# A change to a kernel

A Trainium2 kernel in Tile for eight cores. Each change is traced through the code before it is run; then its result is given, and at the end why.

## The inputs

From the reference program:

~~~python
D_MODEL = 2048
BATCH = 1
SEQ = 512
DEPTH = 1
CHUNK = 64
HEAD_DIM = 128
N_HEADS_SB = 8
N_HEADS_FOX = 8
W_SB = N_HEADS_SB * HEAD_DIM
W_FOX = N_HEADS_FOX * HEAD_DIM
MIX_WIDTH = W_SB + W_FOX
IN_COLS = 3 * W_SB + 3 * W_FOX + N_HEADS_FOX
D_FF = 4 * D_MODEL
Q_BLOCK = 128
EPS = 1e-6
kernel_name = "hybrid_stickbreaking_fox_block"
_drawn_inputs = setup_float32
def setup_float32(seed: int = 0) -> dict:
    key = jax.random.key(0)
    ks = jax.random.split(key, 12)
    f32 = jnp.float32
    x = jax.random.normal(ks[0], (BATCH, SEQ, D_MODEL), f32)
    g_attn = 1.0 + 0.05 * jax.random.normal(ks[1], (DEPTH, D_MODEL), f32)
    w_in = jax.random.normal(ks[2], (DEPTH, D_MODEL, IN_COLS), f32) * D_MODEL ** -0.5
    b_f = jax.random.uniform(ks[3], (DEPTH, N_HEADS_FOX), f32, 1.0, 4.0)
    g_out_sb = 1.0 + 0.05 * jax.random.normal(ks[4], (DEPTH, W_SB), f32)
    g_out_fox = 1.0 + 0.05 * jax.random.normal(ks[5], (DEPTH, W_FOX), f32)
    w_out = jax.random.normal(ks[6], (DEPTH, MIX_WIDTH, D_MODEL), f32) * MIX_WIDTH ** -0.5
    g_mlp = 1.0 + 0.05 * jax.random.normal(ks[7], (DEPTH, D_MODEL), f32)
    w_up = jax.random.normal(ks[8], (DEPTH, D_MODEL, D_FF), f32) * D_MODEL ** -0.5
    w_down = jax.random.normal(ks[9], (DEPTH, D_FF, D_MODEL), f32) * D_FF ** -0.5
    g_final = 1.0 + 0.05 * jax.random.normal(ks[10], (D_MODEL,), f32)
    return {"x": x, "g_attn": g_attn, "w_in": w_in, "b_f": b_f,
            "g_out_sb": g_out_sb, "g_out_fox": g_out_fox, "w_out": w_out,
            "g_mlp": g_mlp, "w_up": w_up, "w_down": w_down, "g_final": g_final}
def setup_float32(seed=0):
    import zlib
    import numpy as np
    out = dict(_drawn_inputs(seed))
    spreads = {}
    factors = {}
    for name, (base, spread) in spreads.items():
        noise = np.random.default_rng([zlib.crc32(name.encode()), seed]).standard_normal(out[name].shape)
        drawn = base * np.exp(spread * noise) if base else spread * noise
        out[name] = __import__('jax').numpy.asarray(drawn.astype(out[name].dtype))
    for name, factor in factors.items():
        out[name] = (out[name] * factor).astype(out[name].dtype)
    return out
def setup_inputs():
    return {k: jnp.asarray(v).astype(jnp.bfloat16) for k, v in setup_float32(0).items()}
~~~

## The kernel

This version passes the check below.

~~~python
import numpy as np
from concourse import mybir, bass
BF = mybir.dt.bfloat16
F32 = mybir.dt.float32
ACT = mybir.ActivationFunctionType
OP = mybir.AluOpType
AX = mybir.AxisListType
EPS = 1e-6
SCALE = 128 ** -0.5
BIG = -1.0e30
def input_shard_spec():
    a = ("core_a", "core_b", "hbm")
    return {"w_up": (None, None, a), "w_down": (None, a, None)}
def kernel(tc, ins, outs):
    nc = tc.nc
    x, w_in, w_out = ins["x"], ins["w_in"], ins["w_out"]
    w_up, w_down = ins["w_up"], ins["w_down"]
    out = outs[0]
    G8 = [list(range(8))]
    sp_pid = nc.sync.partition_id()
    tab = np.zeros((128, 16), np.float32)
    for p in range(128):
        tab[p, p % 16] = 1.0
    tab_d = nc.inline_tensor(tab)
    from contextlib import ExitStack
    es = ExitStack()
    with es:
        cp = es.enter_context(tc.sbuf_pool(name="cp", bufs=1))
        wp = es.enter_context(tc.sbuf_pool(name="wp", bufs=1))
        rp = es.enter_context(tc.sbuf_pool(name="rp", bufs=1))
        sp = es.enter_context(tc.sbuf_pool(name="sp", bufs=2))
        pp = es.enter_context(tc.psum_pool(name="pp", bufs=1))
        def ps(shape, dt=F32):
            return pp.tile(shape, dt, tag="mm", name="mm", bufs=2)
        def pz(shape, dt=F32):
            return pp.tile(shape, dt, tag="pz", name="pz", bufs=4)
        def pt_(shape, dt=F32):
            return pp.tile(shape, dt, tag="pt", name="pt", bufs=2)
        nc.scalar.preload_act_table_set("natural_log_exp_and_others")
        es.enter_context(tc.manual_schedule(engines={mybir.EngineType.PE, mybir.EngineType.DVE, mybir.EngineType.Activation, mybir.EngineType.SP}))
        early = tc.sbuf_pool(name="early", bufs=1)
        ep = early.__enter__()
        xr = cp.tile([128, 2048], BF, name="xr")
        nc.sync.dma_start(out=xr[0:64, :],
                          in_=x[0].rearrange("(b c t) d -> b c t d", b=4, c=8)[:, bass.ds(sp_pid, 1)]
                          .rearrange("b o t d -> b (o t) d"))
        xs0 = ep.tile([128, 16, 64], BF, name="xs0")
        def load_w(dst, col, n=128, parts=1, sel=None):
            st = 16 // parts
            for a in range(0, 16, st) if sel is None else (sel * st,):
                nc.sync.dma_start(
                    out=dst[:, a:a + st, :],
                    in_=w_in[0, a * 128:(a + st) * 128, bass.ds(sp_pid * n + col, n)]
                    .rearrange("(k p) c -> p k c", p=128))
        wq_s = ep.tile([128, 16, 128], BF, name="wq_s")
        wk_s = ep.tile([128, 16, 128], BF, name="wk_s")
        wq_f = ep.tile([128, 16, 128], BF, name="wq_f")
        wk_f = ep.tile([128, 16, 128], BF, name="wk_f")
        wvf = ep.tile([128, 16, 129], BF, name="wvf")
        wvs = ep.tile([128, 16, 128], BF, name="wvs")
        grow = cp.tile([50, 128], BF, name="grow")
        nc.scalar.dma_start(out=grow[0:16, :], in_=ins["g_attn"][0].rearrange("(k p) -> k p", p=128))
        nc.scalar.dma_start(out=grow[16:32, :], in_=ins["g_mlp"][0].rearrange("(k p) -> k p", p=128))
        nc.scalar.dma_start(out=grow[34:50, :], in_=ins["g_final"][:].rearrange("(k p) -> k p", p=128))
        load_w(wq_s[:], 0, parts=2)
        load_w(wk_s[:], 1024, parts=2, sel=0)
        tabs = cp.tile([128, 16], F32, name="tabs")
        bfr = cp.tile([128, 1], BF, name="bfr")
        wo = wp.tile([128, 2, 2048], BF, name="wo")
        wu = [wp.tile([128, 16, 256], BF, name=f"wu{c}") for c in range(4)]
        def loads_1():
            load_w(wk_s[:], 1024, parts=2, sel=1)
        def loads_2():
            load_w(wq_f[:], 3072)
            load_w(wvf[:, :, 0:128], 5120)
            nc.sync.dma_start(out=grow[32:33, :], in_=ins["g_out_sb"][0:1, bass.ds(sp_pid * 128, 128)])
            nc.sync.dma_start(out=grow[33:34, :], in_=ins["g_out_fox"][0:1, bass.ds(sp_pid * 128, 128)])
            load_w(wvf[:, :, 128:129], 6144, 1)
            nc.sync.dma_start(out=bfr[:], in_=ins["b_f"][0, bass.ds(sp_pid, 1)].partition_broadcast(128))
            load_w(wk_f[:], 4096)
            load_w(wvs[:], 2048)
            nc.sync.dma_start(out=tabs[:], in_=tab_d[:])
            nc.sync.dma_start(out=wo[:, 0, :], in_=w_out[0, bass.ds(sp_pid * 128, 128), :])
            nc.sync.dma_start(out=wo[:, 1, :], in_=w_out[0, bass.ds(sp_pid * 128 + 1024, 128), :])
            for c in range(4):
                nc.sync.dma_start(out=wu[c][:], in_=w_up[0, :, c * 256:(c + 1) * 256].rearrange("(k p) c -> p k c", p=128))
        wz = cp.tile([128, 512], BF, name="wz")
        nc.vector.memset(wz[:], 0.0)
        nc.vector.memset(xr[64:128, :], 0.0)
        g = nc.gpsimd
        ones = cp.tile([128, 128], BF, name="ones")
        g.memset(ones[:], 1.0)
        ident = cp.tile([128, 128], BF, name="ident")
        g.affine_select(out=ident[:], in_=ones[:], pattern=[[-1, 128]], compare_op=OP.is_equal,
                        fill=0.0, base=0, channel_multiplier=1)
        onesf = cp.tile([128, 128], F32, name="onesf")
        g.memset(onesf[:], 1.0)
        identf = cp.tile([128, 128], F32, name="identf")
        g.affine_select(out=identf[:], in_=onesf[:], pattern=[[-1, 128]], compare_op=OP.is_equal,
                        fill=0.0, base=0, channel_multiplier=1)
        epsb = cp.tile([128, 1], F32, name="epsb")
        g.memset(epsb[:], EPS)
        zer = cp.tile([128, 512], BF, name="zer")
        g.memset(zer[:], 0.0)
        nones = cp.tile([128, 128], BF, name="nones")
        g.memset(nones[:], -1.0)
        ntx = cp.tile([128, 128], BF, name="ntx")
        g.affine_select(out=ntx[:], in_=nones[:], pattern=[[1, 128]], compare_op=OP.is_ge,
                        fill=0.0, base=0, channel_multiplier=-1)
        mq = cp.tile([128, 128], BF, name="mq")
        g.affine_select(out=mq[:], in_=zer[:, 0:128], pattern=[[-1, 128]], compare_op=OP.is_ge,
                        fill=BIG, base=0, channel_multiplier=1)
        negm = cp.tile([128, 2, 256], BF, name="negm")
        g.affine_select(out=negm[:], in_=zer[:].rearrange("p (a b) -> p a b", a=2), pattern=[[-128, 2], [1, 256]],
                        compare_op=OP.is_gt, fill=BIG, base=0, channel_multiplier=-1)
        ntri = cp.tile([128, 128], BF, name="ntri")
        g.affine_select(out=ntri[:], in_=nones[:], pattern=[[-1, 128]], compare_op=OP.is_ge,
                        fill=0.0, base=0, channel_multiplier=1)
        rsel = cp.tile([128, 2, 128], BF, name="rsel")
        for b in range(2):
            g.memset(rsel[:, b, :], 0.0)
            for r in range(b, 4, 2):
                g.affine_select(out=rsel[:, b, :], in_=rsel[:, b, :], pattern=[[0, 128]], compare_op=OP.not_equal,
                                fill=1.0, base=-r, channel_multiplier=1)
        tmask = cp.tile([128, 16], F32, name="tmask")
        g.affine_select(out=tmask[:], in_=onesf[:, 0:16], pattern=[[-8, 16]], compare_op=OP.is_ge,
                        fill=0.0, base=0, channel_multiplier=1)
        g.affine_select(out=tmask[:], in_=tmask[:], pattern=[[8, 16]], compare_op=OP.is_ge,
                        fill=0.0, base=7, channel_multiplier=-1)
        bf32 = cp.tile([128, 1], F32, name="bf32")
        esel = cp.tile([128, 16], BF, name="esel")
        def warm(n, w=512):
            if n:
                p = pt_([128, 512])
                for _ in range(n):
                    nc.tensor.matmul(p[:, 0:w], lhsT=wz[:, 0:128], rhs=wz[:, 0:w], start=True, stop=True)
        warm(7)
        gT = cp.tile([128, 16], F32, name="gT")
        gp = pt_([128, 64], BF)
        nc.tensor.transpose(gp[:, 0:16], grow[0:16, :], ident[0:16, 0:16])
        nc.vector.tensor_copy(gT[:], gp[:, 0:16])
        hh = [rp.tile([128, 2, 8, 16, 16], BF, name=f"hh{h}") for h in range(2)]
        xrT = cp.tile([128, 16, 64], BF, name="xrT")
        def hview(pc):
            return hh[pc // 2][:, pc % 2].rearrange("p r a c -> p r (a c)")
        def hT(k, b0, b1):
            v = hview(k // 4).rearrange("p r (k b t) -> p k b r t", k=4, b=4)[:, k % 4]
            return v[:, b0] if b1 == b0 + 1 else v[:, b0:b1]
        hC = ep.tile([128, 16, 4, 128], BF, name="hC")
        def relayout(pc):
            nc.vector.tensor_copy(
                hC[:, pc * 4:pc * 4 + 4].rearrange("p k b (r t) -> p (k b) r t", r=8),
                hview(pc).rearrange("p r (kb t) -> p kb r t", t=16))
        def norm_x(cc):
            sq = ep.tile([128, 16, 64], BF, name="xsq")
            tmp = ep.tile([128, 16, 64], F32, name="xtmp")
            tp = []
            for a in range(4):
                p = pz([128, 8, 64])
                for k in range(8):
                    kk = (a % 2) * 8 + k
                    nc.tensor.matmul(p[:, k, :], lhsT=xr[:, kk * 128:(kk + 1) * 128], rhs=ident[:, 0:64],
                                     start=(k == 0), stop=True, skip_group_check=True)
                w = slice((a % 2) * 8, (a % 2) * 8 + 8)
                if a < 2:
                    nc.scalar.activation(sq[:, w, :], p[:], ACT.Square)
                else:
                    nc.vector.tensor_tensor(out=tmp[:, w, :], in0=p[:],
                                            in1=gT[:, w].unsqueeze(2).to_broadcast([128, 8, 64]), op=OP.mult)
                    tp.append(p)
            pss = pt_([128, 64])
            for k in range(16):
                nc.tensor.matmul(pss[:], lhsT=ones[:], rhs=sq[:, k, :], start=(k == 0), stop=(k == 15))
            rl = ep.tile([128, 64], F32, name="rl")
            nc.scalar.activation(rl[:], pss[:], ACT.Ln, bias=epsb[:], scale=1.0 / 2048)
            rb = ep.tile([128, 64], F32, name="rb")
            nc.scalar.activation(rb[:], rl[:], ACT.Exp, scale=-0.5)
            for pc in range(4):
                w = slice(pc * 4, pc * 4 + 4)
                nc.vector.tensor_tensor(out=xs0[:, w, :], in0=tmp[:, w, :],
                                        in1=rb[:].unsqueeze(1).to_broadcast([128, 4, 64]), op=OP.mult)
                inc = cc.remote_dma_broadcast_einops(hview(pc), xs0[:, w, :].rearrange("p k f -> p (k f)"),
                                                     remote_sem=cc.sems[8 + pc], repeat="R p f -> S p R f")
                cc.wait_inc(cc.sems[8 + pc], inc, acquire=[hview(pc)])
                if pc == 1:
                    nc.vector.tensor_copy(wk_s[0:1, 8, 0:1], xs0[0:1, 7, 0:1])
                    loads_1()
            nc.vector.tensor_copy(wq_f[0:1, 0, 0:1], xs0[0:1, 15, 0:1])
            loads_2()
            for a in range(2):
                nc.scalar.activation(xrT[:, a * 8:(a + 1) * 8, :], tp[a][:], ACT.Copy)
        gT2 = cp.tile([128, 34], F32, name="gT2")
        def gains2():
            gp2 = pt_([128, 64], BF)
            nc.tensor.transpose(gp2[:, 0:50], grow[:, :], ident[0:50, 0:50])
            nc.vector.tensor_copy(gT2[:], gp2[:, 16:50])
        qs = cp.tile([128, 512], BF, name="qs")
        ks = cp.tile([128, 512], BF, name="ks")
        qf = cp.tile([128, 512], BF, name="qf")
        kf = cp.tile([128, 512], BF, name="kf")
        vs = [cp.tile([128, 128], BF, name=f"vs{i}") for i in range(4)]
        vf = [cp.tile([128, 128], BF, name=f"vf{i}") for i in range(4)]
        fl = [cp.tile([128, 2], F32, name=f"fl{h}") for h in range(2)]
        def qkv_pair():
            pq, pk = ps([128, 512]), ps([128, 512])
            for pc in range(4):
                for p, w in ((pq, wq_s), (pk, wk_s)):
                    for k in range(pc * 4, pc * 4 + 4):
                        nc.tensor.matmul(p[:], lhsT=w[:, k, :], rhs=hT(k, 0, 4), start=(k == 0), stop=(k == 15))
                relayout(pc)
            nc.vector.tensor_scalar(out=qs[:], in0=pq[:], scalar1=SCALE, scalar2=None, op0=OP.mult)
            nc.scalar.activation(ks[:], pk[:], ACT.Copy)
        def qkv_t(dst, w, h, sc, act=False):
            p = ps([128, 256])
            for k in range(16):
                nc.tensor.matmul(p[:], lhsT=w[:, k, :], rhs=hT(k, 2 * h, 2 * h + 2), start=(k == 0), stop=(k == 15))
            o = dst[:, h * 256:(h + 1) * 256]
            if sc:
                nc.vector.tensor_scalar(out=o, in0=p[:], scalar1=SCALE, scalar2=None, op0=OP.mult)
            elif act:
                nc.scalar.activation(o, p[:], ACT.Copy)
            else:
                nc.vector.tensor_copy(o, p[:])
        def qkv_v(i, fox_side):
            h, b = i // 2, i % 2
            n = 129 if fox_side else 128
            w = wvf if fox_side else wvs
            p = ps([128, n])
            for k in range(16):
                nc.tensor.matmul(p[:], lhsT=hC[:, k, i, :], rhs=w[:, k, :], start=(k == 0), stop=(k == 15))
            if fox_side:
                nc.scalar.activation(fl[h][:, b:b + 1], p[:, 128:129], ACT.Identity, bias=bf32[:])
                nc.scalar.activation(vf[i][:], p[:, 0:128], ACT.Copy)
            else:
                nc.vector.tensor_copy(vs[i][:], p[:])
        lfs = []
        crow = [cp.tile([128, 128], BF, name=f"crow{h}") for h in range(2)]
        chls = [cp.tile([128, 128], BF, name=f"chl{h}") for h in range(2)]
        for h in range(2):
            g.memset(chls[h][:], 0.0)
        def gates(h):
            ab = sp.tile([128, 2], F32, tag="g_ab", name="g_ab")
            nc.scalar.activation(ab[:], fl[h][:], ACT.Abs)
            e = sp.tile([128, 2], F32, tag="g_e", name="g_e")
            nc.scalar.activation(e[:], ab[:], ACT.Exp, scale=-1.0)
            l = sp.tile([128, 2], F32, tag="g_l", name="g_l")
            nc.scalar.activation(l[:], e[:], ACT.Ln, bias=1.0)
            yield
            lf = sp.tile([128, 2], F32, tag="g_lf", name="g_lf")
            nc.vector.scalar_tensor_tensor(out=lf[:], in0=fl[h][:], scalar=0.0, in1=l[:], op0=OP.min, op1=OP.subtract)
            hib = cp.tile([128, 2], BF, name=f"lfh{h}")
            nc.vector.tensor_copy(hib[:], lf[:])
            lob = cp.tile([128, 2], BF, name=f"lfl{h}")
            nc.vector.tensor_tensor(out=lob[:], in0=lf[:], in1=hib[:], op=OP.subtract)
            lfs.append((hib, lob))
            yield
            cps = pt_([128, 2])
            for b in range(2):
                i = 2 * h + b
                for j in range(i + 1):
                    for t in range(2):
                        nc.tensor.matmul(cps[:, b:b + 1], lhsT=(ntx if j == i else nones)[:],
                                         rhs=lfs[j // 2][t][:, j % 2:j % 2 + 1], start=(b == 0 and j == 0 and t == 0),
                                         stop=True, skip_group_check=True)
            chl = chls[h]
            nc.vector.tensor_copy(chl[:, 0:2], cps[:])
            nc.vector.tensor_tensor(out=chl[:, 2:4], in0=cps[:], in1=chl[:, 0:2], op=OP.subtract)
            yield
            tp = pt_([128, 128], BF)
            nc.tensor.transpose(tp[:], chl[:], ident[:])
            nc.vector.tensor_copy(crow[h][:], tp[:])
        mixT = cp.tile([128, 4, 2, 128], BF, name="mixT")
        def head_out(h, head, o, rs):
            ss = sp.tile([128, 2], F32, tag="hss", name="hss", bufs=3)
            for b in range(2):
                junk = sp.tile([128, 128], BF, tag="hj", name="hj")
                nc.scalar.activation(junk[:], o[:, b, :], ACT.Square, accum_out=ss[:, b:b + 1],
                                     **({} if rs is None else {"scale": rs[:, b:b + 1]}))
            lnv = sp.tile([128, 2], F32, tag="hln", name="hln", bufs=3)
            nc.scalar.activation(lnv[:], ss[:], ACT.Ln, bias=epsb[:], scale=1.0 / 128)
            r = sp.tile([128, 2], F32, tag="hr", name="hr", bufs=3)
            nc.scalar.activation(r[:], lnv[:], ACT.Exp, scale=-0.5)
            yield
            on = sp.tile([128, 2, 128], BF, tag="on", name="on", bufs=3)
            for b in range(2):
                if rs is None:
                    nc.vector.tensor_scalar(out=on[:, b, :], in0=o[:, b, :], scalar1=r[:, b:b + 1], scalar2=None,
                                            op0=OP.mult)
                else:
                    nc.vector.tensor_scalar(out=on[:, b, :], in0=o[:, b, :], scalar1=r[:, b:b + 1],
                                            scalar2=rs[:, b:b + 1], op0=OP.mult, op1=OP.mult)
            yield
            tp = pt_([128, 2, 128], BF)
            for b in range(2):
                nc.tensor.transpose(tp[:, b, :], on[:, b, :], ident[:])
            nc.vector.tensor_scalar(out=mixT[:, 2 * h:2 * h + 2, head, :], in0=tp[:],
                                    scalar1=gT2[:, 16 + head:17 + head], scalar2=None, op0=OP.mult)
        def sb(h):
            n2 = h + 1
            q = qs[:, h * 256:(h + 1) * 256]
            zp, hi, lo, abt = {}, {}, {}, {}
            for jp in reversed(range(n2)):
                z = pz([128, 2, 256])
                for jj in range(2):
                    j = 2 * jp + jj
                    w = slice(128 if j == 2 * h + 1 else 0, 256)
                    nc.tensor.matmul(z[:, jj, w], lhsT=ks[:, j * 128:(j + 1) * 128], rhs=q[:, w], start=(jj == 0),
                                     stop=True, skip_group_check=True)
                if jp == h:
                    nc.tensor.matmul(z[:, 0, 0:128], lhsT=ident[:], rhs=negm[:, 0, 0:128], start=False, stop=True,
                                     skip_group_check=True)
                    nc.tensor.matmul(z[:, 1, :], lhsT=ident[:], rhs=negm[:, 1, :], start=False, stop=True,
                                     skip_group_check=True)
                zp[jp] = z
            def chain(jp):
                ab = sp.tile([128, 2, 256], F32, tag="ab", name="ab")
                nc.scalar.activation(ab[:], zp[jp][:], ACT.Abs)
                nc.scalar.activation(ab[:], ab[:], ACT.Exp, scale=-1.0)
                nc.scalar.activation(ab[:], ab[:], ACT.Ln, bias=1.0)
                abt[jp] = ab
            def split(jp):
                s = sp.tile([128, 2, 256], F32, tag="spl", name="spl")
                nc.vector.scalar_tensor_tensor(out=s[:], in0=zp[jp][:], scalar=0.0, in1=abt[jp][:], op0=OP.max, op1=OP.add)
                th = sp.tile([128, 2, 256], BF, tag="sphi", name="sphi", bufs=3)
                nc.vector.tensor_copy(th[:], s[:])
                tl = sp.tile([128, 2, 256], BF, tag="splo", name="splo", bufs=3)
                nc.vector.tensor_tensor(out=tl[:], in0=s[:], in1=th[:], op=OP.subtract)
                hi[jp] = th
                lo[jp] = tl
            chain(h)
            yield
            if h:
                chain(0)
            yield
            split(h)
            yield
            if h:
                split(0)
            yield
            aT = {}
            for jp in reversed(range(n2)):
                z = zp[jp]
                for jj in range(2):
                    j = 2 * jp + jj
                    seq = [(jq, t) for jq in range(j, 2 * n2) for t in ((hi, lo) if jq == j else (hi,))]
                    for jq, t in seq:
                        w = slice(128 if jq == 2 * h + 1 else 0, 256)
                        nc.tensor.matmul(z[:, jj, w], lhsT=(ntri[:] if jq == j else nones[:]),
                                         rhs=t[jq // 2][:, jq % 2, w], start=False, stop=True,
                                         skip_group_check=True)
                a = sp.tile([128, 2, 256], BF, tag="aT", name="aT", bufs=3)
                nc.scalar.activation(a[:], z[:], ACT.Exp)
                aT[jp] = a
                if jp:
                    yield
            yield
            o = pt_([128, 2, 128])
            for b in range(2):
                i = 2 * h + b
                for j in range(i + 1):
                    nc.tensor.matmul(o[:, b, :], lhsT=aT[j // 2][:, j % 2, b * 128:(b + 1) * 128], rhs=vs[j][:],
                                     start=(b == 0 and j == 0), stop=True, skip_group_check=True)
            yield from head_out(h, 0, o, None)
        def fox(h):
            nm = sp.tile([128, 2], F32, tag="nm", name="nm")
            p = sp.tile([128, 2, 512], BF, tag="pf", name="pf")
            s = sp.tile([128, 2], F32, tag="psm", name="psm")
            zs = []
            z = None
            for b in range(2):
                i = 2 * h + b
                nk = (i + 1) * 128
                if b == 0 or h:
                    z = pz([128, 512])
                    off = 0
                else:
                    off = 128
                first = off == 0
                zz = z[:, off:off + nk]
                nc.tensor.matmul(zz, lhsT=qf[:, i * 128:(i + 1) * 128], rhs=kf[:, 0:nk], start=first, stop=True,
                                 skip_group_check=True)
                for j in range(i + 1):
                    nc.tensor.matmul(zz[:, j * 128:(j + 1) * 128], lhsT=rsel[:, j % 2, :], rhs=crow[j // 2][:],
                                     start=False, stop=True, skip_group_check=True)
                nc.tensor.matmul(zz[:, i * 128:nk], lhsT=ident[:], rhs=mq[:], start=False, stop=True,
                                 skip_group_check=True)
                zs.append(zz)
            for b in range(2):
                nc.vector.tensor_reduce(out=nm[:, b:b + 1], in_=zs[b], axis=AX.X, op=OP.max, negate=True)
            yield
            for b in range(2):
                nk = (2 * h + b + 1) * 128
                nc.scalar.activation(p[:, b, 0:nk], zs[b], ACT.Exp, bias=nm[:, b:b + 1], accum_out=s[:, b:b + 1])
            yield
            n = 4 * h + 3
            tp = (pz if h else pt_)([128, n, 128], BF)
            idx = [(b, j) for b in range(2) for j in range(2 * h + b + 1)]
            for m, (b, j) in enumerate(idx):
                nc.tensor.transpose(tp[:, m, :], p[:, b, j * 128:(j + 1) * 128], ident[:])
            pT = sp.tile([128, 7, 128], BF, tag="pT", name="pT")
            nc.vector.tensor_copy(pT[:, 0:n, :], tp[:])
            rs = sp.tile([128, 2], F32, tag="prs", name="prs")
            nc.vector.reciprocal(rs[:], s[:])
            yield
            o = (pz if h else pt_)([128, 2, 128])
            for m, (b, j) in enumerate(idx):
                nc.tensor.matmul(o[:, b, :], lhsT=pT[:, m, :], rhs=vf[j][:], start=(m == 0), stop=True,
                                 skip_group_check=True)
            yield from head_out(h, 1, o, rs)
        def fin_gen(gn):
            for _ in gn:
                pass
        rcv = [rp.tile([128, 2048], BF, name=f"rcv{b}") for b in range(4)]
        wT = [cp.tile([128, 16, 16], F32, name=f"wT{b}") for b in range(4)]
        ev2 = [cp.tile([128, 1], F32, name=f"ev2_{b}") for b in range(4)]
        def a2a(cc, sem, dst, src):
            inc = cc.remote_dma_broadcast_einops(dst[:], src[:], remote_sem=sem, rearrange="R (S t) f -> S (R t) f")
            cc.wait_inc(sem, inc, acquire=[dst[:]])
        def outproj(i, hook=None, act=(0, 2)):
            pt = sp.tile([128, 2048], BF, tag="part", name="part", bufs=2)
            for c in range(4):
                p = (ps, pz)[c % 2]([128, 512])
                for hd in range(2):
                    nc.tensor.matmul(p[:], lhsT=mixT[:, i, hd, :], rhs=wo[:, hd, c * 512:(c + 1) * 512],
                                     start=(hd == 0), stop=(hd == 1))
                if c in act:
                    nc.scalar.activation(pt[:, c * 512:(c + 1) * 512], p[:], ACT.Copy)
                else:
                    nc.vector.tensor_copy(pt[:, c * 512:(c + 1) * 512], p[:])
                if hook is not None and c in hook:
                    hook[c]()
            return pt
        def send(cc, i, pt):
            a2a(cc, cc.sems[i], rcv[i], pt)
        w3 = []
        def colsum(sq):
            part = sp.tile([128, 16], F32, tag="cs", name="cs")
            nc.vector.tensor_reduce(out=part[:], in_=sq[:].rearrange("p k t -> p t k"), axis=AX.X, op=OP.add)
            return part
        def pick(gs):
            jk = sp.tile([128, 16], F32, tag="pj", name="pj")
            t = sp.tile([128, 1], F32, tag="pk", name="pk")
            nc.vector.tensor_tensor_reduce(out=jk[:], in0=gs, in1=tmask[:], scale=1.0, scalar=0.0, op0=OP.mult,
                                           op1=OP.add, accum_out=t[:])
            return t
        def bk(t):
            return t.unsqueeze(1).to_broadcast([128, 16, 16])
        def bt(t):
            return t.unsqueeze(2).to_broadcast([128, 16, 16])
        def mid(cc, i):
            h, b = i // 2, i % 2
            y = pz([128, 16, 16])
            if i == 1:
                for k in range(16):
                    nc.tensor.matmul(y[:, k, :], lhsT=xr[:, k * 128:(k + 1) * 128], rhs=ident[:, i * 16:(i + 1) * 16],
                                     start=(k == 0), stop=True, skip_group_check=True)
                yield
            for k in range(16):
                nc.tensor.matmul(y[:, k, :], lhsT=rcv[i][:, k * 128:(k + 1) * 128], rhs=esel[:],
                                 start=(k == 0 and i != 1), stop=True, skip_group_check=True)
            x1 = y if i == 1 else wT[i]
            if i != 1:
                nc.vector.tensor_tensor(out=wT[i][:], in0=y[:], in1=xrT[:, :, i * 16:(i + 1) * 16], op=OP.add)
            xs = sp.tile([128, 16, 16], BF, tag="xs", name="xs")
            nc.vector.tensor_tensor(out=xs[:], in0=x1[:], in1=bt(gT2[:, 0:16]), op=OP.mult)
            inc = cc.remote_dma_broadcast_einops(hh[h][:, b].rearrange("p r k t -> p r (k t)"),
                                                 xs[:].rearrange("p k t -> p (k t)"),
                                                 remote_sem=cc.sems[4 + i], repeat="R p f -> S p R f")
            cc.wait_inc(cc.sems[4 + i], inc, acquire=[hh[h][:, b].rearrange("p r k t -> p r (k t)")])
            sq = sp.tile([128, 16, 16], F32, tag="sqf", name="sqf")
            nc.scalar.activation(sq[:], x1[:], ACT.Square)
            yield
            cs = colsum(sq)
            yield
            gs = pt_([128, 16])
            nc.tensor.matmul(gs[:], lhsT=onesf[:], rhs=cs[:], start=True, stop=True)
            v = sp.tile([128, 16], F32, tag="v2", name="v2")
            nc.vector.tensor_scalar(out=v[:], in0=gs[:], scalar1=1.0 / 2048, scalar2=EPS, op0=OP.mult, op1=OP.add)
            nc.vector.tensor_tensor(out=wT[i][:], in0=x1[:], in1=bk(v[:]), op=OP.mult)
            vp = pick(v[:])
            nc.vector.scalar_tensor_tensor(out=ev2[i][:], in0=vp[:], scalar=EPS, in1=vp[:], op0=OP.mult, op1=OP.mult)
            if i == 3:
                for t in range(2):
                    w3.append(lp.tile([128, 16, 16], BF, name=f"w3_{t}"))
                nc.vector.tensor_copy(w3[0][:], wT[3][:])
                nc.vector.tensor_tensor(out=w3[1][:], in0=wT[3][:], in1=w3[0][:], op=OP.subtract)
        def up(h, u):
            for f in range(8):
                p = ps([128, 256])
                for k in range(16):
                    nc.tensor.matmul(p[:], lhsT=wu[f // 2][:, k, (f % 2) * 128:(f % 2 + 1) * 128],
                                     rhs=hh[h][:, :, :, k, :], start=(k == 0), stop=(k == 15))
                r = sp.tile([128, 256], BF, tag="ur", name="ur", bufs=3)
                nc.scalar.activation(r[:], p[:], ACT.Relu)
                t = lp.tile([128, 256], BF, tag="u", name="u", bufs=12)
                nc.vector.tensor_tensor(out=t[:], in0=r[:], in1=r[:], op=OP.mult)
                u.append(t)
                yield
        def down(cc, i, u, rcv2):
            b = i % 2
            pt = sp.tile([128, 2048], BF, tag="part", name="part", bufs=2)
            for c in range(4):
                p = ps([128, 512])
                for f in range(8):
                    nc.tensor.matmul(p[:], lhsT=u[f][:, b * 128:(b + 1) * 128], rhs=wd[c][:, f, :],
                                     start=(f == 0), stop=(f == 7))
                if c % 2 == 0:
                    nc.scalar.activation(pt[:, c * 512:(c + 1) * 512], p[:], ACT.Copy)
                else:
                    nc.vector.tensor_copy(pt[:, c * 512:(c + 1) * 512], p[:])
            a2a(cc, cc.sems[i], rcv2[i], pt)
        def down_last(cc, i, u, rcv2, hook):
            b = i % 2
            pt = sp.tile([128, 2048], BF, tag="part", name="part", bufs=2)
            def a2a_part(lo, hi, sem):
                inc = cc.remote_dma_broadcast_einops(rcv2[i][:, lo:hi], pt[:, lo:hi], remote_sem=sem,
                                                     rearrange="R (S t) f -> S (R t) f")
                cc.wait_inc(sem, inc, acquire=[rcv2[i][:, lo:hi]])
            for c in range(8):
                p = ps([128, 256])
                w = slice(c * 256, (c + 1) * 256)
                for f in range(8):
                    nc.tensor.matmul(p[:], lhsT=u[f][:, b * 128:(b + 1) * 128],
                                     rhs=wd[c // 2][:, f, (c % 2) * 256:(c % 2 + 1) * 256],
                                     start=(f == 0), stop=(f == 7))
                    if f == 3 and c + 0.5 in hook:
                        hook[c + 0.5]()
                if c % 2:
                    nc.scalar.activation(pt[:, w], p[:], ACT.Copy)
                else:
                    nc.vector.tensor_copy(pt[:, w], p[:])
                if c == 5:
                    a2a_part(0, 1536, cc.sems[8])
                if c == 7:
                    a2a_part(1536, 2048, cc.sems[i])
                if c in hook:
                    hook[c]()
        def out_dma(eng, i, fin, a=0, b=128):
            eng.dma_start(
                out=out[0, i * 128:(i + 1) * 128, :].rearrange("(r t) (c d) -> t c r d", r=8, c=8)[a // 8:b // 8],
                in_=fin[i][a:b])
        def final(cc, i, rcv2, fin, ks=((0, 16),)):
            single = len(ks) == 1
            sq = sp.tile([128, 16, 16], F32, tag="sqf", name="sqf")
            sg = lp.tile([128, 2, 16, 8], BF, tag="sg", name="sg", bufs=2)
            sgv = sg[:].rearrange("p a t c -> p c a t")
            ys = [pz([128, k1 - k0, 16]) for k0, k1 in ks]
            if single:
                src = [lp.tile([128, 16, 16], F32, tag="xo", name="xo", bufs=2)]
            else:
                src = ys
                for (k0, k1), y in zip(ks, ys):
                    for t in range(2):
                        nc.tensor.matmul(y[:], lhsT=ident[:], rhs=w3[t][:, k0:k1], start=(t == 0), stop=True,
                                         skip_group_check=True)
                yield
            gs = None if single else pt_([128, 16])
            if not single:
                sqb = lp.tile([128, 16, 16], BF, tag="sqb", name="sqb", bufs=1)
            for n, (k0, k1) in enumerate(ks):
                y = ys[n]
                for k in range(k0, k1):
                    nc.tensor.matmul(y[:, k - k0, :], lhsT=rcv2[i][:, k * 128:(k + 1) * 128], rhs=esel[:],
                                     start=(k == 0 and single), stop=True, skip_group_check=True)
                w = slice(k0, k1)
                if single:
                    nc.vector.tensor_tensor(out=src[0][:], in0=y[:], in1=wT[i][:], op=OP.add)
                    nc.scalar.activation(sq[:], src[0][:], ACT.Square)
                else:
                    nc.scalar.activation(sqb[:, w], y[:], ACT.Square)
                    if n == 0:
                        out_dma(nc.scalar, 2, fin)
                nc.vector.tensor_tensor(out=sgv[:, k0 // 2:k1 // 2], in0=src[n][:].rearrange("p (c a) t -> p c a t", a=2),
                                        in1=gT2[:, 18 + k0:18 + k1].rearrange("p (c a) -> p c a", a=2).unsqueeze(3)
                                        .to_broadcast([128, (k1 - k0) // 2, 2, 16]), op=OP.mult)
                if k1 < 16:
                    yield
            if not single:
                for k in range(16):
                    nc.tensor.matmul(gs[:], lhsT=ones[:], rhs=sqb[:, k, :],
                                     start=(k == 0), stop=(k == 15))
            else:
                cs = colsum(sq)
                yield
                gs = pt_([128, 16])
                nc.tensor.matmul(gs[:], lhsT=onesf[:], rhs=cs[:], start=True, stop=True)
            ms = pick(gs[:])
            lnv = sp.tile([128, 1], F32, tag="lnv", name="lnv", bufs=4)
            nc.scalar.activation(lnv[:], ms[:], ACT.Ln, bias=ev2[i][:], scale=1.0 / 2048)
            r = sp.tile([128, 1], F32, tag="rstd", name="rstd", bufs=4)
            nc.scalar.activation(r[:], lnv[:], ACT.Exp, scale=-0.5)
            tp = pt_([128, 2, 128], BF)
            for a in range(2):
                nc.tensor.transpose(tp[:, a, :], sg[:, a, :, :].rearrange("p t c -> p (t c)"), ident[:])
            fo = sp.tile([128, 2, 128], BF, tag="fo", name="fo")
            nc.vector.tensor_scalar(out=fo[:], in0=tp[:], scalar1=r[:], scalar2=None, op0=OP.mult)
            yield
            pieces = ((0, 128),) if single else ((0, 64), (64, 128))
            for n, (a, b) in enumerate(pieces):
                sem = cc.sems[4 + i] if n == 0 else cc.sems[9]
                inc = cc.remote_dma_broadcast_einops(fin[i][a:b], fo[a:b].rearrange("p a d -> p (a d)"),
                                                     remote_sem=sem, repeat="R p f -> S p R f")
                cc.wait_inc(sem, inc, acquire=[fin[i][a:b]])
                if i != 2:
                    out_dma(nc.sync, i, fin, a, b)
        with tc.collective(replica_groups=G8, shared_outs=[t[:] for t in rcv] + [t[:] for t in hh], sems=12) as cc:
            norm_x(cc)
            ga, gb = gates(0), gates(1)
            s0, s1 = sb(0), sb(1)
            f0, f1 = fox(0), fox(1)
            m0, m1, m2, m3 = [mid(cc, i) for i in range(4)]
            warm(6)
            qkv_pair()
            next(s0)
            next(s1)
            next(s0)
            qkv_t(qf, wq_f, 0, 1)
            next(s0)
            qkv_t(qf, wq_f, 1, 1)
            next(s0)
            nc.scalar.copy(bf32[:], bfr[:])
            next(s1)
            qkv_v(0, 1)
            qkv_v(1, 1)
            next(ga)
            next(s1)
            next(ga)
            next(s0)
            qkv_t(kf, wk_f, 0, 0, True)
            next(ga)
            next(s1)
            next(s1)
            fin_gen(ga)
            qkv_v(2, 1)
            next(f0)
            qkv_v(0, 0)
            next(f0)
            qkv_v(1, 0)
            next(f0)
            next(s0)
            qkv_v(3, 1)
            next(gb)
            next(f0)
            next(s1)
            next(s0)
            next(gb)
            gains2()
            qkv_t(kf, wk_f, 1, 0)
            next(f0)
            next(gb)
            fin_gen(s0)
            fin_gen(f0)
            nc.scalar.copy(esel[:], tabs[:])
            qkv_v(2, 0)
            fin_gen(gb)
            next(f1)
            p0 = outproj(0, {1: lambda: next(f1)})
            send(cc, 0, p0)
            qkv_v(3, 0)
            next(f1)
            next(s1)
            p1 = outproj(1, {0: lambda: next(f1), 1: lambda: next(s1)}, (0, 2, 3))
            send(cc, 1, p1)
            next(f1)
            fin_gen(s1)
            fin_gen(f1)
            next(m0)
            p2 = outproj(2, {1: lambda: (next(m1), next(m1))})
            send(cc, 2, p2)
            next(m0)
            p3 = outproj(3)
            send(cc, 3, p3)
            next(m1)
            early.__exit__(None, None, None)
            lp = es.enter_context(tc.sbuf_pool(name="lp", bufs=1))
            wd = [lp.tile([128, 8, 512], BF, name=f"wd{c}") for c in range(4)]
            fin = [lp.tile([128, 8, 256], BF, name=f"fin{b}") for b in range(4)]
            u0 = []
            g0 = up(0, u0)
            next(g0)
            fin_gen(m0)
            fin_gen(m1)
            next(m2)
            next(g0)
            next(m2)
            next(m3)
            next(g0)
            fin_gen(m2)
            next(m3)
            for c in range(4):
                nc.vector.tensor_copy(wd[c][0:1, 0, 0:1], ident[0:1, 0:1])
            for c in range(4):
                nc.sync.dma_start(out=wd[c][:], in_=w_down[0, :, c * 512:(c + 1) * 512].rearrange("(k p) c -> p k c", p=128))
            next(g0)
            fin_gen(m3)
            fin_gen(g0)
        rcv2 = rcv
        with tc.collective(replica_groups=G8, shared_outs=[t[:] for t in rcv2] + [t[:] for t in fin], sems=10) as cc:
            down(cc, 0, u0, rcv2)
            down(cc, 1, u0, rcv2)
            u1 = []
            g1 = up(1, u1)
            e0, e1, e2 = [final(cc, i, rcv2, fin) for i in range(3)]
            e3 = final(cc, 3, rcv2, fin, ((0, 12), (12, 16)))
            next(g1)
            next(e0)
            next(g1)
            next(e0)
            next(e1)
            next(g1)
            fin_gen(e0)
            next(e1)
            next(g1)
            fin_gen(e1)
            fin_gen(g1)
            down(cc, 2, u1, rcv2)
            down_last(cc, 3, u1, rcv2, {2: lambda: next(e2), 4.5: lambda: next(e2), 4: lambda: fin_gen(e2)})
            next(e3)
            next(e3)
            next(e3)
            fin_gen(e3)
~~~

## The check

Each version is built for the chip and then run in the instruction-level simulator with its race detector on. The run must end, and the outputs must be finite and agree with the reference within bounds. A version can fail by a data race, a semaphore race, a deadlock, NaN or inf, wrong values, a read of memory that it has not written, or a refusal by the build. The simulator fills memory that was never written with NaN and refuses most reads of bytes that still belong to an earlier tile. Tile gives a tile its slot at its first write; tiles of one tag take their slots in the order in which the code first writes them, while other ready work may be reordered; a deadlock over slots is found when the kernel is built.

## Change 1, to the kernel above

~~~diff
--- before.py
+++ after.py
@@ -331,14 +331,14 @@
             yield
             if h:
                 chain(0)
-            yield
+                yield
             split(h)
-            yield
-            if h:
-                split(0)
             yield
             aT = {}
             for jp in reversed(range(n2)):
+                if jp < h:
+                    split(jp)
+                    yield
                 z = zp[jp]
                 for jj in range(2):
                     j = 2 * jp + jj
@@ -613,11 +613,9 @@
             qkv_pair()
             next(s0)
             next(s1)
-            next(s0)
             qkv_t(qf, wq_f, 0, 1)
             next(s0)
             qkv_t(qf, wq_f, 1, 1)
-            next(s0)
             nc.scalar.copy(bf32[:], bfr[:])
             next(s1)
             qkv_v(0, 1)
@@ -629,39 +627,39 @@
             qkv_t(kf, wk_f, 0, 0, True)
             next(ga)
             next(s1)
-            next(s1)
             fin_gen(ga)
             qkv_v(2, 1)
             next(f0)
-            qkv_v(0, 0)
-            next(f0)
-            qkv_v(1, 0)
-            next(f0)
-            next(s0)
+            next(s1)
             qkv_v(3, 1)
             next(gb)
             next(f0)
+            next(gb)
+            qkv_v(0, 0)
+            next(f0)
+            next(gb)
+            qkv_v(1, 0)
+            fin_gen(gb)
+            next(s0)
+            next(f0)
             next(s1)
             next(s0)
-            next(gb)
+            next(f0)
+            qkv_t(kf, wk_f, 1, 0, True)
             gains2()
-            qkv_t(kf, wk_f, 1, 0)
-            next(f0)
-            next(gb)
             fin_gen(s0)
             fin_gen(f0)
+            next(f1)
             nc.scalar.copy(esel[:], tabs[:])
             qkv_v(2, 0)
-            fin_gen(gb)
-            next(f1)
             p0 = outproj(0, {1: lambda: next(f1)})
             send(cc, 0, p0)
+            next(f1)
             qkv_v(3, 0)
+            next(s1)
             next(f1)
-            next(s1)
-            p1 = outproj(1, {0: lambda: next(f1), 1: lambda: next(s1)}, (0, 2, 3))
+            p1 = outproj(1, {1: lambda: next(s1), 2: lambda: next(f1)}, (0, 2, 3))
             send(cc, 1, p1)
-            next(f1)
             fin_gen(s1)
             fin_gen(f1)
             next(m0)
~~~

### Trace

1. The diff, hunk by hunk.
 - `sb`, first part: the `yield` after `chain(0)` moves under `if h:`, and the early `split(0)` is removed. It touches tags "ab", "spl", "sphi", "splo" and the `zp` banks.
 - `sb`, loop: `if jp < h: split(jp); yield` now precedes the matmuls into `zp[jp]`.
 - Driver, start: two `next(s0)` are removed.
 - Driver, middle: `s1`, `f0`, `gb`, `qkv_v(0,0)`, `qkv_v(1,0)`, `qkv_v(3,1)` and `gains2()` are reordered, and `qkv_t(kf, wk_f, 1, 0)` gains `True`. It touches tags "pt", "pz", "mm" and `kf`, `gT2`, `vs`, `vf`, `fl`.
 - Driver, end: `next(f1)`, `next(s1)`, `qkv_v(3,0)` and the hooks of `outproj(1)` move. No shape, pool or semaphore number changes.

2. The yields of `sb` after the change.
 - `sb(0)`: z and `chain(0)` Y1; `split(0)` Y2; jp=0 (0<0 false), matmuls, Exp, no inner yield, Y3; `o` and statistics Y4; `on` Y5; transposes, end. Five yields.
 - `sb(1)`: two z and `chain(1)` Y1; `chain(0)` Y2; `split(1)` Y3; jp=1 (1<1 false), matmuls, Exp, `if jp: yield` Y4; jp=0, `split(0)` Y5; matmuls, Exp, Y6; `o` and statistics Y7; `on` Y8; end. Eight yields.

3. Does any bare `next` exhaust its generator and raise StopIteration?
 - `s0`: after `qkv_pair`, after `qkv_t(qf,..0..)`, after the second `next(ga)`, after `fin_gen(gb)`, and after `next(s1)` that follows. That is five, then `fin_gen(s0)`.
 - `s1`: after the first `next(s0)`, after `bf32`, after the first and third `next(ga)`, after `next(f0)` 1, after `next(f0)` 4, after `qkv_v(3,0)`, and in the hook of `outproj(1)` at c=1. That is eight, then `fin_gen`.
 - `f0`: five nexts against reduce, Exp, pT, statistics, `on`: five. `f1`: before `esel`, hook c=1 of p0, after `send`, before p1, hook c=2: five.
 - `ga`, `gb`: three each against three yields. Counts match.

4. Is a value read before its writer is traced inside `sb(1)`? At Y4, jp=1 runs j=2 and j=3; `range(j, 2 * n2)` gives jq in {2,3}, and `t[jq // 2]` is only `hi[1]`/`lo[1]`, set by `split(1)` at Y3. At Y6, j=0 uses jq 0..3: `hi[0]`, `lo[0]` from Y5 and `hi[1]`. `abt[0]` comes from Y2. No KeyError and no unwritten tile.

5. Does the late `split(0)` see a `zp[0]` already altered by accumulation? `in0=zp[jp][:]` must be raw logits. The jp=1 matmuls write `z = zp[1]`, another bank. Matmuls into `zp[0]` are traced after `split(0)`, so Tile orders the DVE read before them. The has_written bits of `zp[0]` were set by its own `start=(jj == 0)` group, and nobody else writes that bank while it is live; per the Trainium skill's PSUM page, flags-0 matmuls then add. The sum is unchanged.

6. Producers for the moved readers.
 - `gb` Y1 reads `fl[1]`: columns from `qkv_v(2,1)` and `qkv_v(3,1)`, both earlier. `gb` Y3 reads `lfs[0]`, `lfs[1]`; `ga` was finished and `gb` appended at Y2.
 - `f0` Y1 reads `crow[0]` (`fin_gen(ga)`), `qf`, and `kf[:, 0:256]` from `qkv_t(kf, wk_f, 0, 0, True)`. `f0` Y4 reads `vf[0]`, `vf[1]`: the first two `qkv_v`.
 - `s0` Y4 reads `vs[0]`, `vs[1]`: `qkv_v(0,0)` and `qkv_v(1,0)` come just before.
 - `fin_gen(s0)` and `fin_gen(f0)` read `gT2`, written by `gains2()` two lines above.
 - `f1` Y1 reads all of `kf` and `crow[1]`: both done. `f1` Y4 reads `vf[0..3]`.
 - `s1` Y7 reads `vs[0..3]`: `qkv_v(2,0)` and `qkv_v(3,0)` both precede it.
 - `outproj(0)`, `(1)` read `mixT` rows 0 and 1 from h=0. Rows 2 and 3 are written by `fin_gen(s1)`, `fin_gen(f1)` before `outproj(2)`.

7. Tag "pt", two slots: is a third live tile ever asked for?
 - `cps` and `tp` of gates, and `tp` of `f0` Y3, each finish inside their own step.
 - `s0` Y4 takes one (`o`, live to Y5); `f0` Y4 takes the other (live to its Y5). Between them only `next(s1)` Y6 runs, which takes none. Both `on` steps then read them out before `gains2` asks for `gp2`.
 - `s1` Y7 holds one until its Y8; between them `f1` Y4 takes "pz" since h=1. Closed: at most two live.

8. Tag "pz", four slots. `norm_x` tiles are read out by its `xrT` copies. A (`s0`) lives to Exp at Y3, B and C (`s1`) to Y4 and Y6; `f0`'s D is taken after A and B are finished. `f1` Y1 takes two with C already finished; `outproj(0)` c=1 takes a third, read out before the hook. c=3 takes one more after the hook's Exp has ended both z tiles. `f1` Y3's `tp` ends in its step (7·128·2 = 1792 bytes, one bank). `f1`'s `o` plus `outproj(1)` c=1 is two. No cycle.

9. Two-slot and three-slot SBUF tags.
 - "ab": `s0`, `s1` chain(1), then `s1` chain(0) at `s1` Y2 needs the first back. Its last reader is `split(0)` at `s0` Y2, traced before `qkv_t(qf, wq_f, 1, 1)`, so earlier. This was the tight one after removing two `next(s0)`; it holds.
 - "sphi"/"splo": three tiles in three slots. "aT": three in three.
 - "on", "hr", "hss": the fourth (`f1` at Y4/Y5) reuses `s0`'s, finished long before. "pf", "nm", "psm", "prs", "pT": two each.

10. Could a peer's `mid` overwrite `hh` while this core still reads it? The last such reads are `qkv_t(kf, wk_f, 1, 0, True)` through `hT`; `qkv_v` reads `hC`. A peer sends from `m0` only after its `rcv[0]` holds this core's part, which needs `outproj(0)` here. Those matmuls follow the `kf` ones on PE, and the Trainium skill's TensorE page has matmuls completing in program order. The order holds, and `send` order with semaphores 0 to 3 is untouched.

11. Legality of `True` in `qkv_t`: `nc.scalar.activation(o, p[:], ACT.Copy)` reads PSUM and writes BF16 SBUF, legal on ScalarE. The writes to `kf` halves are disjoint, and the reader `f1` is later. The rounding point is the same bf16 store.

12. Weighing. Every new read has an earlier writer, every slot's last reader is traced before the next claimant, so the in-order engines have only backward dependencies. The riskiest new access is the late `split(0)` of `zp[0]`, closed by `split(jp)` standing before `z = zp[jp]`; next is the "pt" pair of `s0` and `f0`, closed by `next(s0)`, `next(f0)` before `gains2()`. The forecast is a pass.

Verdict before the run: it passes the check (chance of passing: 95 in 100).

### Result

The version passed the check.

## Why change 1 passed

A near version deadlocked:

~~~text
concourse.bass_interp.DeadlockException: Deadlock detected!
Tile pt_711 (needed by I-712, InstMatmult from kernel.py::270) is waiting for a slot of tag 'pt' (without tag= or offset=, a tile's tag is its name) of pool 'pp' (bufs=2); all of that tag's slots are held by pt_685, pt_698.
If the tiles on a line above must be live at the same time, raise bufs= for their tag or give some of them another tag.
Core 0, ins I-713, InstTensorCopy from kernel.py::271 deadlocked waiting for instruction I-712, InstMatmult from kernel.py::270 to complete in instruction I-713
[cut]
~~~

From that version to this one:

~~~diff
--- before.py
+++ after.py
@@ -640,7 +640,7 @@
             next(gb)
             qkv_v(1, 0)
+            fin_gen(gb)
             next(s0)
             next(f0)
-            fin_gen(gb)
             next(s1)
             next(s0)
~~~

The easiest place to break is tag `pt`, which has `bufs=2`. At `next(s0)` after `qkv_v(1, 0)`, `sb(0)` runs `o = pt_([128, 2, 128])` and takes one slot. At the following `next(f0)`, `fox(0)` runs `o = (pz if h else pt_)([128, 2, 128])` and, since h is 0, takes the other. Both stay held until the `on` instructions of the next `next(s0)` and `next(f0)`.

`fin_gen(gb)` also needs a `pt` slot, for `tp = pt_([128, 128], BF)`, whose transpose is copied to `crow`. This version runs it before both `o` tiles are written, so it finds a slot. Between those two steps and the `on` steps stands only `next(s1)`, which takes no `pt` tile.

The near version ran `fin_gen(gb)` after both. Its message says `pt_711` waits while `pt_685` and `pt_698` hold all slots, and `InstTensorCopy` waits on `InstMatmult`. Counted back from the first diff's line 331, lines 270 and 271 are the transpose and the copy to `crow` that end `gates`. With `ga` finished long before and `fin_gen(gb)` the only line moved, they are those of `gb`, and the two holders are the `o` tiles. On the engines' listed order, the `on` instructions that would free a slot stood behind that copy on the vector engine.

The rule is from the check's text and the message: same-tag tiles take slots in code order, so a third waits for one of two to be released.

On a chip. No chip run of this version is shown, and a pass in the simulator leaves that open.

The trace in hindsight. The forecast was right. Step 7 decided it: it counts the `pt` tiles and says that between the two `o` tiles and their `on` steps "only `next(s1)` Y6 runs, which takes none". That is exactly what the near version broke by putting `fin_gen(gb)` there. Step 7 does not name that placement, and step 12 ranks the late `split(0)` above it.

Step 8 is false where it says "`norm_x` tiles are read out by its `xrT` copies": only the two tiles with `a >= 2` are put in `tp` and copied to `xrT`; the two with `a < 2` are read by `ACT.Square`. The four-slot count is unaffected.

The pass settles the slot and value doubts for the simulator.

To carry over. When steps of interleaved generators sharing a two-slot tag are reordered, list which tile each step leaves live at its yield, and check that, where two tiles are live, no step asking for a third slot stands before a step that reads one of those tiles out.
